# A change to a kernel

A Trainium2 kernel in raw Bass. Each change is traced through the code before it is run; then its result is given, and at the end why.

## The inputs

From the reference program:

~~~python
D_MODEL = 1024
BATCH = 1
SEQ = 256
DEPTH = 1
DEC_BATCH = 1
DEC_SEQ = 1024
PAST_LEN = 128
GLA_HEADS = 4
GLA_DK = D_MODEL // 8
GLA_DV = D_MODEL // 4
GLA_QK_W = GLA_HEADS * GLA_DK
GLA_V_W = GLA_HEADS * GLA_DV
GLA_RANK = 16
GLA_TAU = 16.0
GLA_CHUNK = 64
DILATED_GROUPS = ((128, 1), (512, 4), (2048, 16))
N_GROUPS = len(DILATED_GROUPS)
ATT_HEADS = 4
ATT_HD = 128
ATT_W = N_GROUPS * ATT_HEADS * ATT_HD
ATT_OUT_W = ATT_HEADS * ATT_HD
ATT_QBLOCK = 64
NEG_INF = -1e30
D_FF = 4 * D_MODEL
PLE_DIM = 256
RMS_EPS = 1e-6
IN_SIZES = (GLA_QK_W, GLA_QK_W, GLA_V_W, GLA_V_W, GLA_RANK, GLA_RANK,
            ATT_W, ATT_W, ATT_W, D_MODEL, D_MODEL)
D_IN = sum(IN_SIZES)
kernel_name = "hybrid_gla_dilated_attn_encoder"
_drawn_inputs = setup_inputs
def setup_inputs(seed: int = 0) -> dict:
    key = jax.random.key(seed)
    ks = jax.random.split(key, 24)
    f32 = jnp.float32
    def nrm(k, shape, scale):
        return jax.random.normal(k, shape, f32) * scale
    def gain(k, shape):
        return 1.0 + 0.05 * jax.random.normal(k, shape, f32)
    return {
        "x_prompt": nrm(ks[0], (BATCH, SEQ, D_MODEL), 1.0),
        "x_sample": nrm(ks[1], (DEC_BATCH, DEC_SEQ, D_MODEL), 1.0),
        "p_prompt": nrm(ks[2], (DEPTH, BATCH, SEQ, PLE_DIM), 1.0),
        "p_sample": nrm(ks[3], (DEPTH, DEC_BATCH, DEC_SEQ, PLE_DIM), 1.0),
        "norm_mix_g": gain(ks[4], (D_MODEL,)),
        "w_in": nrm(ks[5], (D_MODEL, D_IN), D_MODEL ** -0.5),
        "gla_wa2_f": nrm(ks[6], (GLA_RANK, GLA_QK_W), GLA_RANK ** -0.5),
        "gla_ba_f": nrm(ks[7], (GLA_QK_W,), 0.1),
        "gla_wa2_b": nrm(ks[8], (GLA_RANK, GLA_QK_W), GLA_RANK ** -0.5),
        "gla_ba_b": nrm(ks[9], (GLA_QK_W,), 0.1),
        "gla_norm_g": gain(ks[10], (GLA_DV,)),
        "attn_qnorm_g": gain(ks[11], (N_GROUPS, ATT_HD)),
        "attn_knorm_g": gain(ks[12], (N_GROUPS, ATT_HD)),
        "w_branch_a": nrm(ks[13], (GLA_V_W, D_MODEL), GLA_V_W ** -0.5),
        "w_branch_b": nrm(ks[14], (ATT_OUT_W, D_MODEL), ATT_OUT_W ** -0.5),
        "w_out": nrm(ks[15], (D_MODEL, D_MODEL), D_MODEL ** -0.5),
        "norm_mlp_g": gain(ks[16], (D_MODEL,)),
        "w_mlp1": nrm(ks[17], (D_MODEL, D_FF), D_MODEL ** -0.5),
        "w_mlp2": nrm(ks[18], (D_FF, D_MODEL), D_FF ** -0.5),
        "norm_ple_g": gain(ks[19], (D_MODEL,)),
        "w_ple_gate": nrm(ks[20], (D_MODEL, D_MODEL), D_MODEL ** -0.5),
        "w_ple_proj": nrm(ks[21], (PLE_DIM, D_MODEL), PLE_DIM ** -0.5),
    }
def setup_inputs(seed=0):
    import zlib
    import numpy as np
    out = dict(_drawn_inputs(seed))
    spreads = {}
    factors = {'gla_ba_f': 5.698,
     'gla_ba_b': 5.756,
     'gla_norm_g': 3.433,
     'attn_qnorm_g': 8.0,
     'attn_knorm_g': 8.0,
     'norm_ple_g': 26.935}
    for name, (base, spread) in spreads.items():
        noise = np.random.default_rng([zlib.crc32(name.encode()), seed]).standard_normal(out[name].shape)
        drawn = base * np.exp(spread * noise) if base else spread * noise
        out[name] = __import__('jax').numpy.asarray(drawn.astype(out[name].dtype))
    for name, factor in factors.items():
        out[name] = (out[name] * factor).astype(out[name].dtype)
    return out
~~~

## The kernel

This version passes the check below. Parts that the changes do not touch are left out, as marked.

~~~python
from contextlib import ExitStack
import concourse.bass as bass
from concourse import mybir
ALU = mybir.AluOpType
ACT = mybir.ActivationFunctionType
F32 = mybir.dt.float32
FR = mybir.dt.float32r
U8 = mybir.dt.uint8
I32 = mybir.dt.int32
P = 128
MAP_BYTES = 212832
EPS = 1e-6
MASKED = 1e32
class Chain:
    def __init__(self):
        self.n, self.base = 0, 0
    def value(self):
        self.n += 1
        return self.base + self.n + 1
    def enter(self, i, per):
        self.before, self.per, self.n = self.n, per, 0
        self.base = self.base + self.before + i * per
# ... lines 23 to 25 left out
def encoder(nc, a, out_p, out_s):
    D = a["x_sample"].shape[2]
    TS, TP = a["x_sample"].shape[1], a["x_prompt"].shape[1]
    T = TS + TP
# ... lines 30 to 32 left out
    DK, DV = 128, 256
# ... lines 34 to 48 left out
    N_HEAD = 1
# ... lines 50 to 59 left out
    with ExitStack() as ctx:
# ... lines 61 to 67 left out
        ROW = T * 4
# ... lines 69 to 72 left out
        O_WORK = O_RAW + 4096
        O_SMALL = O_WORK + 18 * ROW
        def at(name, shape, dt, off):
            return nc.alloc_sbuf_tensor_at(name, shape, dt, offset=base + off)
        act_hi = at("act_hi", [P, KT, T], FR, 0)
        act_lo = at("act_lo", [P, KT, T], FR, O_HLO)
        w_hi = at("w_hi", [P, 2, 1024], FR, O_WHI)
        w_lo = at("w_lo", [P, 2, 1024], FR, O_WLO)
# ... lines 81 to 83 left out
        ar = work[:, 6:18, :]
# ... lines 85 to 87 left out
        sq_parts = at("sq_parts", [P, 2, T], FR, O_WORK + 6 * ROW)
        oq_parts = at("oq_parts", [P, T], FR, O_WORK + 12 * ROW)
        ob_hi = at("ob_hi", [P, 4, T], FR, O_WORK)
        ob_lo = at("ob_lo", [P, 4, T], FR, O_WORK + 4 * ROW)
        merged = work[:, 8:16, :]
        xres = work[:, 0:8, :]
        p_hi = at("p_hi", [P, 2, T], FR, O_WORK + 14 * ROW)
        p_lo = at("p_lo", [P, 2, T], FR, O_WORK + 16 * ROW)
        x_pieces = at("x_pieces", [P, 16, 4, 320], FR, 0)
        x_m4 = at("x_m4", [P, 4, 2, 2, 320], FR, O_WORK + 8 * ROW)
        x_m2 = at("x_m2", [P, 4, 2, 2, 320], FR, O_WORK + 12 * ROW)
        x_pieces_f = at("x_pieces_f", [P, 16, 4, 320], F32, 0)
        x_m4_f = at("x_m4_f", [P, 4, 2, 2, 320], F32, O_WORK + 8 * ROW)
        work_r = at("work_r", [P, 18, T], FR, O_WORK)
        raw_1 = at("raw_1", [P, 1024], F32, O_WHI)
        ring = [at(f"ring{r}", [P, 2, 512], FR, off) for r, off in enumerate((O_WLO, O_WHI + 4096, O_WLO + 4096))]
# ... lines 104 to 110 left out
        op_tiles = [at("op0", [P, 8, 640], FR, O_WORK + 8 * ROW)[:], at("op1", [P, 8, 640], FR, O_WORK + 12 * ROW)[:],
                    at("op2", [P, 8, T], FR, 0)[:, :, 640:T], at("op3", [P, 8, T], FR, 8 * ROW)[:, :, 640:T]]
# ... lines 113 to 124 left out
        shared = pos[0]
        pr = at("pr", [P, 2, 256], F32, shared)
        prt = at("prt", [P, 2, 256], F32, shared + 2048)
        bias_w = at("bias_w", [P, 256], F32, shared + 4096)
        bias_b = at("bias_b", [P, P], F32, shared + 5120)
        amat = at("amat", [P, 2, P], F32, shared)
        kdn = at("kdn", [P, 2, 2, P], F32, shared + 1024)
        state = at("state", [P, 2, 2, DV], F32, shared + 3072)
        x_next = at("x_next", [P, T], F32, shared)
        pos[0] = shared + 7168
        dist_w = small("dist_w", [P, 256])
        dist_2 = small("dist_2", [P, P])
        dist_8 = small("dist_8", [P, P])
# ... lines 138 to 143 stand in the diff
        lowrank = small("lowrank", [96, T], FR)
        wa2 = small("wa2", [96, 2, DK], FR)
        ba = small("ba", [P, 2])
        st = small("st", [P, 2 * BLK])
        wa2_raw = at("wa2_raw", [P, DK], F32, pos[0])
        st_t = small("st_t", [2 * BLK, P])
# ... lines 150 to 162 left out
        eps = small("eps", [P, 1])
# ... lines 164 to 168 left out
        bank = [banks[:, i, :] for i in range(8)]
# ... lines 170 to 199 left out
        pool_own, dve_own, act_own = sem("pool_own"), sem("dve_own"), sem("act_own")
# ... lines 201 to 212 left out
        sq_low, sq_ready, ss_done, ln_done, r_ready, qk_ready = (
            sem("sq_low"), sem("sq_ready"), sem("ss_done"), sem("ln_done"), sem("r_ready"), sem("qk_ready"))
        sq_made, sq_folded = sem("sq_made"), sem("sq_folded")
        vt_done, vn_ready = sem("vt_done"), sem("vn_ready")
        scores_done, max_done, exp_done = sem("scores_done"), sem("max_done"), sem("exp_done")
        prt_done, prt_read, pv_done, o_read = sem("prt_done"), sem("prt_read"), sem("pv_done"), sem("o_read")
        stt_done, stt_read, stat_stored = sem("stt_done"), sem("stt_read"), sem("stat_stored", 16)
# ... lines 220 to 233 left out
        osq_sum, osq_ready, oss_done, gate_ready, head_done, oa_stored = (
# ... lines 235 to 344 left out
                return flat.rearrange("p (j l) -> p j l", j=shaped.shape[1])
            return flat
        def x_row(e):
            return work[:, 17, :] if e else x_next[:]
        wb_row = (work[:, 1, :], work[:, 2, :], ar[:, 9, :])
        Y_ROW, B_ROW = (10, 2), (11, 7)
# ... lines 351 to 362 stand in the diff
        def gate_row(j):
            if j >= 4:
                return work[:, 4 + j, :]
            return x_next[:] if j % 2 else work[:, 12, :]
        def staging(j):
            return work[:, 12 if j >= 4 and j % 2 else 13, :]
# ... lines 369 to 861 left out
        def _(pe):
# ... lines 863 to 866 left out
            def steps(slot, c, k0, k1, kt, hi, lo, out=None, first=True, column=lambda k: k):
                t0, tw = CHUNKS[c]
                out = bank[c][:, 0:tw] if out is None else out
                for k in range(k0, k1):
# ... lines 871 to 875 left out
                    mm = nc.tensor.matmul(out, wl, rh, start=False, stop=k == kt - 1, skip_group_check=True)
                return mm
# ... lines 878 to 883 left out
            def transposed_x(c, k0, k1):
                for k in range(k0, k1):
# ... lines 886 to 890 left out
                    for i, t in enumerate(range(*X_TILES[c])):
                        mm = nc.tensor.transpose(bank[3 + q % 5][:, i * P:i * P + P], x_in[:, t, k * P:k * P + P],
                                                 ident[:])
                    mm.then_inc(x_tr, 1)
            def low_rank(c, k0, k1):
# ... lines 896 to 902 left out
                for k in range(k0, k1):
                    nc.tensor.matmul(out, w_hi[:, 0, k * P + 32:k * P + 96], act_hi[:, k, t0:t0 + tw],
                                     start=k == 0, stop=False, skip_group_check=True)
                    mm = nc.tensor.matmul(out, w_hi[:, 0, k * P:k * P + 64], act_lo[:, k, t0:t0 + tw],
                                          start=False, stop=k == KT - 1, skip_group_check=True)
                if k1 == KT:
                    mm.then_inc(mm_done, 1)
# ... lines 910 to 916 left out
            transposed_x(2, 0, 4)
            low_rank(1, 0, 3)
            transposed_x(2, 4, KT)
            low_rank(1, 3, KT)
            low_rank(2, 0, KT)
            pe.wait_ge(const_dve, 2)
# ... lines 923 to 940 stand in the diff
                    i = (4, 5, 9).index(tau)
                    if i == 0:
                        pe.wait_ge(evac, slab_chunks(N_HEAD + 3 * g + 3) + h * (3 * SLOTS) + 1)
                        pe.wait_ge(prt_read, 10 * u + 1)
                    elif i == 1:
                        pe.wait_ge(o_read, 10 * u + 1)
                    else:
                        pe.wait_ge(vn_ready, 3 * u + 2)
                    for m in range(4 * i, min(4 * i + 4, BLK)):
                        mm = nc.tensor.transpose(bank[6 if i == 1 else 5][:, (m % 4) * P:(m % 4 + 1) * P],
                                                 vz[:, m * P:m * P + P], ident[:])
                    mm.then_inc(vt_done, 1)
                b, at_ = divmod(tau - T_BLOCK, BSTEP)
                if at_ == 0 and 0 <= b < BLK:
                    if b == 0:
                        pe.wait_ge(qk_ready, 2 * u + 3)
                    if b >= 2:
                        pe.wait_ge(max_done, 10 * u + b)
# ... lines 959 to 964 left out
                if at_ == 1 and 1 <= b <= BLK:
# ... lines 966 to 971 left out
                    for i, (m, c0) in enumerate(pieces(g, b)):
                        mm = nc.tensor.transpose(bank[5][:, i * P:i * P + P], pr[:, b % 2, c0:c0 + P], ident[:])
                    mm.then_inc(prt_done, 1)
                b, at_ = divmod(tau - T_BLOCK - 8, BSTEP)
                if at_ == 0 and 0 <= b < BLK:
# ... lines 977 to 980 left out
                    for i, (m, c0) in enumerate(pc):
                        mm = nc.tensor.matmul(bank[6][:, 0:P], ar[:, 2, m * P:m * P + P],
                                              prt[:, b % 2, i * P:i * P + P], start=i == 0, stop=i == len(pc) - 1)
                    mm.then_inc(pv_done, 1)
                if tau == T_STAT and g < 2:
                    pe.wait_ge(exp_done, 10 * u + 11)
                    nc.tensor.transpose(bank[7][0:2 * BLK, 0:P], st[:, 0:2 * BLK], ident[:]).then_inc(stt_done, 1)
            def gla_steps(h, tick):
                if tick in T_LR:
                    d = T_LR.index(tick)
                    if d == 0:
                        pe.wait_ge(wa2_split, 2 * h + 3)
                        pe.wait_ge(stt_read, 2 * h + 3)
# ... lines 994 to 996 left out
                    for c, (t0, tw) in enumerate(CHUNKS):
                        mm = nc.tensor.matmul(bank[(3, 4, 7)[c]][:, 0:tw], wa2[:, d, :],
                                              lowrank[:, t0:t0 + tw], start=True, stop=True)
                    mm.then_inc(lr_done, 1)
                if tick in T_VT:
# ... lines 1002 to 1007 left out
                    for q in range(4):
                        src = z[:, 0 if q % 2 else 5, :]
                        tile = 2 * i + q // 2
                        mm = nc.tensor.transpose(bank[5 + i % 2][:, q * P:q * P + P], src[:, tile * P:tile * P + P],
                                                 ident[:])
                    mm.then_inc(gvt_done, 1)
# ... lines 1014 to 1048 left out
                if at_ == 1:
# ... lines 1050 to 1057 left out
                    for d, tile in ((0, j), (1, jb)):
                        for v in range(2):
                            mm = nc.tensor.matmul(bank[6 + d][:, v * P:v * P + P], state[:, d, j % 2, v * P:v * P + P],
# ... lines 1061 to 1065 left out
            for h in range(H):
                for tick in range(24 * SLOTS):
# ... lines 1068 to 1072 left out
                    mm = steps((N_HEAD + t) % 2, c, k, k + 1, KT, act_hi, act_lo)
# ... lines 1074 to 1084 left out
            def column_sums(row):
                for c, (t0, tw) in enumerate(CHUNKS):
                    mm = nc.tensor.matmul(bank[3 + c][:, 0:tw], ones[:], row[:, t0:t0 + tw],
                                          start=True, stop=True, skip_group_check=True)
                return mm
            def out_tile(i, e, last):
                n = N_C2 + e + 2 * i
                xt = x_row(e).rearrange("p (n d) -> p n d", d=P)
                def transposed_x_in():
                    pe.wait_ge(xn_loaded[e], 32 * i + 32)
                    pe.wait_ge(xt_read, 6 * i + 3 * e + 1)
                    for c, (t0, tw) in enumerate(CHUNKS):
                        for q in range(tw // P):
                            mm = nc.tensor.transpose(bank[3 + c][:, q * P:q * P + P], xt[:, t0 // P + q, :], ident[:])
# ... lines 1099 to 1118 left out
            def s_product(g):
# ... lines 1120 to 1140 left out
                if unsplit(g):
                    for a in range(4):
                        pe.wait_ge(xs_sum, X_SUMS.index((m, a)) + 2)
                        for j in range(2):
                            mm = nc.tensor.matmul(bank[2 * (g % 4) + j][:, 0:320], ring_f[(g + 1) % 3][:, a * P:a * P + P],
                                                  x_sum_at(m, a)[:, j, :], start=a == 0, stop=a == 3, skip_group_check=True)
                elif i == 0:
                    for a in range(4):
                        pe.wait_ge(xs_low, X_LOWS.index((m, a)) + 2)
                        for j in range(2):
                            mm = part(a, j)
                else:
                    for j in range(2):
                        for a in range(4):
                            mm = part(a, j)
# ... lines 1156 to 1172 left out
            def transposed_p(i):
                if i == 0:
                    pe.wait_ge(p_loaded, 64)
                for q in range(4):
                    e, m = divmod(4 * i + q, NT)
                    mm = nc.tensor.transpose(bank[i][:, q * P:q * P + P], work[:, 16 + e, m * P:m * P + P], ident[:])
                mm.then_inc(p_tr, 1)
            def v_product(h):
# ... lines 1181 to 1193 left out
                for j in range(2):
                    out = bank[2 * p + j][:, 0:320]
                    for a in range(4):
# ... lines 1197 to 1200 left out
                        mm = nc.tensor.matmul(out, wl, xh, start=False, stop=a == 3, skip_group_check=True)
# ... lines 1202 to 1217 left out
            def transposed_y(j, c):
                t0, tw = CHUNKS[c]
                pe.wait_ge(y_ready, 3 * j + c + 2)
                for q in range(tw // P):
                    mm = nc.tensor.transpose(bank[y_bank(j, c)][:, q * P:q * P + P],
                                             gate_row(j)[:, t0 + q * P:t0 + q * P + P], ident[:])
                mm.then_inc(yt_done, 1)
            def projected(half):
                n = N_P1 if half else N_P0
                pe.wait_ge(p_low, 6)
                for jt in range(4):
                    for c, (t0, tw) in enumerate(CHUNKS):
# ... lines 1230 to 1237 left out
                        mm = steps(w_slot(n), c, 0, 2, 2, p_hi, p_lo, column=lambda k: 4 * k + jt)
                        mm.then_inc(mm_done if jt == 3 else pp_done, 1)
# ... lines 1240 to 1265 left out
        def _(act):
            A = nc.scalar.activation
            own = Chain()
            def split_high(n, slot, width=1024):
                act.wait_ge(w_loaded, 16 * n + 32)
                act.wait_ge(mm_done, slab_chunks(n - 1) + 1)
                A(w_hi[:, slot, 0:width], w_raw[:, 0:width], ACT.Copy).then_inc(w_high, 1)
# ... lines 1273 to 1283 left out
            def x_highs(c, k0, k1):
                t0, tw = CHUNKS[c]
                for k in range(k0, k1):
                    q = c * KT + k
                    act.wait_ge(x_tr, q + 1)
                    A(act_hi[:, k, t0:t0 + tw], bank[3 + q % 5][:, 0:tw], ACT.Copy, scale=g_mix[:, k:k + 1]
# ... lines 1290 to 1297 left out
            A(w_hi[:, 0, :], w_raw[:], ACT.Copy).then_inc(w_high, 1)
# ... lines 1299 to 1302 left out
            A(w_hi[:, 1, :], w_raw[:], ACT.Copy).then_inc(w_high, 1)
            x_highs(2, 0, KT)
            act.wait_ge(const_dma, 80)
            for c, (t0, tw) in enumerate(CHUNKS):
# ... lines 1307 to 1309 left out
                A(ar[0:32, 2, t0:t0 + tw], bank[c][32:64, 0:tw], ACT.Copy).then_inc(lr_high, 1)
                act.wait_ge(x_norm, NT + c + 1)
                for r0 in (0, 64):
                    A(lowrank[r0:r0 + 32, t0:t0 + tw], ar[0:32, 3, t0:t0 + tw], ACT.Copy).then_inc(lr_high, 1)
# ... lines 1314 to 1316 left out
            def unit_steps(h, g, tau):
                u = 3 * h + g
                kz, qz = (z[:, 3 * (g % 2) + i, :] for i in range(2))
                if tau in (-40, -23):
                    e = int(tau == -23)
                    act.wait_ge(evac, slab_chunks(N_HEAD + 3 * g + 1 + e) + h * (3 * SLOTS) + 1)
                    if g == 0 and e == 0:
                        act.wait_ge(head_done, h + 1)
# ... lines 1325 to 1344 stand in the diff
                    c0, c1 = key_columns(g, b)
                    A(pr[:, b % 2, c0:c1], pr[:, b % 2, c0:c1], ACT.Exp, bias=st[:, b:b + 1], scale=-1.0,
                      accum_out=st[:, BLK + b:BLK + b + 1]).then_inc(exp_done, 1)
                b, at_ = divmod(tau - T_BLOCK - 6, BSTEP)
                if at_ == 0 and 0 <= b < BLK:
                    act.wait_ge(prt_done, 10 * u + b + 2)
                    if b >= 2:
                        act.wait_ge(pv_done, 10 * u + b)
                    w_ = P * len(pieces(g, b))
                    A(prt[:, b % 2, 0:w_], bank[5][:, 0:w_], ACT.Copy).then_inc(prt_read, 1)
            def gla_steps(h, tick):
                if tick == T_WA2:
                    act.wait_ge(head_loaded, 64 * (h + 1))
                    act.wait_ge(lr_done, 2 * h + 1)
                    for d, raw in enumerate((wa2_raw[32:64, :], wa2_raw[64:96, :])):
                        A(wa2[32:64, d, :], raw, ACT.Copy)
                        A(wa2[64:96, d, :], raw, ACT.Copy).then_inc(wa2_high, 1)
                if tick == T_CW + 1:
                    act.wait_ge(cexp_in, h + 2)
                    A(cw[:, 0:3, :], cw[:, 0:3, :], ACT.Exp).then_inc(cexp_out, 1)
                if tick in T_Y:
# ... lines 1366 to 1369 left out
                    for c, (t0, tw) in enumerate(CHUNKS):
                        ins = A(ar[:, Y_ROW[d], t0:t0 + tw], bank[(3, 4, 7)[c]][:, 0:tw], ACT.Identity, bias=ba[:, d:d + 1])
                    ins.then_inc(y_read, 1)
                if tick in T_EXP:
                    d = T_EXP.index(tick)
                    act.wait_ge(prep_d, 8 * h + d + 2)
                    A(ar[:, B_ROW[d], :], ar[:, B_ROW[d], :], ACT.Exp).then_inc(act_own, 1)
                    act.wait_ge(act_own, own.value())
                if tick == T_LN:
                    for d in range(2):
                        A(ar[:, B_ROW[d], :], ar[:, B_ROW[d], :], ACT.Ln, bias=ones[:, 0:1]).then_inc(prep_a, 1)
                if tick in T_DECAY:
                    d = T_DECAY.index(tick)
                    act.wait_ge(prep_d, 8 * h + 2 * d + 5)
                    if d == 0:
                        act.wait_ge(qk_ready, 6 * h + 7)
                    else:
                        act.wait_ge(ob_ready, h + 2)
                    A(ar[:, 3 * d, :], ar[:, Y_ROW[d], :], ACT.Exp, scale=1.0 / 16)
                    A(ar[:, 3 * d + 1, :], ar[:, Y_ROW[d], :], ACT.Exp, scale=-1.0 / 16).then_inc(prep_a, 1)
                    A(ebt[:, d, :], span[:, d, :], ACT.Exp, scale=1.0 / 16).then_inc(prep_a, 1)
                def decayed(j):
# ... lines 1392 to 1394 left out
                    A(kdn[:, j % 2, :, :], bank[3][:, 2 * P:4 * P].rearrange("p (d s) -> p d s", d=2), ACT.Copy
# ... lines 1396 to 1403 left out
                if tick == T_OUT + 12:
                    act.wait_ge(oss_done, 3 * h + 4)
                    for c, (t0, tw) in enumerate(CHUNKS):
                        A(ar[:, 10, t0:t0 + tw], bank[3 + c][:, 0:tw], ACT.Ln, bias=eps[:], scale=1.0 / DV).then_inc(act_own, 1)
                        act.wait_ge(act_own, own.value())
                    A(ar[:, 10, :], ar[:, 10, :], ACT.Exp, scale=-0.5).then_inc(gate_ready, 1)
# ... lines 1410 to 1415 left out
                if 0 <= j < 5 and at_ == 0:
# ... lines 1417 to 1419 left out
                    for d, tile in ((0, j), (1, NT - 1 - j)):
                        act.wait_ge(o_done, 20 * h + 2 * j + d + 2)
                        A(o_gla[:, :, tile * P:tile * P + P], bank[6 + d][:, 0:DV].rearrange("p (v t) -> p v t", v=2),
                          ACT.Copy).then_inc(go_copied, 1)
            start = own.base + own.n
            with act.Fori(0, H) as h:
                own.enter(h, 5)
                for tick in range(24 * SLOTS + 1):
                    t, r = divmod(tick, 24)
                    if tick % 8 == 0 and tick:
# ... lines 1430 to 1456 left out
                        for dst, src in parts:
                            ins = A(dst, src, ACT.Copy, scale=DK ** -0.5 if tt == 9 else 1.0)
# ... lines 1459 to 1730 left out
            for j in range(KT):
                n = N_G + j
                split_high(n + 1, w_slot(n + 1))
                if j == 0:
                    act.wait_ge(x1_ss, 5)
                    act.wait_ge(n_r, 2)
                    for c, (t0, tw) in enumerate(CHUNKS):
                        A(r_bc[:, t0:t0 + tw], bank[3 + c][:, 0:tw], ACT.Ln, bias=eps[:], scale=1.0 / D).then_inc(n_ln, 1)
                    act.wait_ge(n_ln, 4)
                    A(r_bc[:], r_bc[:], ACT.Exp, scale=-0.5).then_inc(n_r, 1)
# ... lines 1741 to 1751 left out
        def _(dve):
            v_ = nc.vector
            own = Chain()
            def split_low(n, slot, width=1024):
                dve.wait_ge(w_high, n + 2)
                v_.tensor_tensor(w_lo[:, slot, 0:width], w_raw[:, 0:width], w_hi[:, slot, 0:width].bitcast(F32),
                                 ALU.subtract).then_inc(w_split, 1)
# ... lines 1759 to 1763 left out
            def squares(t, before):
# ... lines 1765 to 1767 left out
                v_.tensor_tensor_reduce(out=x_sq2[:], in0=x_in[:, t, :], in1=x_in[:, t, :], scale=1.0, scalar=0.0,
                                        op0=ALU.mult, op1=ALU.add, accum_out=ssx[:, t:t + 1]).then_inc(x_sumsq_d, 1)
            def normed_x(g):
                dve.wait_ge(x_r, g + 1)
                for t in (2 * g, 2 * g + 1):
                    v_.tensor_scalar(x_in[:, t, :], x_in[:, t, :], rx[:, t:t + 1], None, ALU.mult).then_inc(x_norm, 1)
            def x_lows(c, k0, k1):
                t0, tw = CHUNKS[c]
                for k in range(k0, k1):
                    q = c * KT + k
                    dve.wait_ge(x_high, q + 1)
                    v_.scalar_tensor_tensor(out=act_lo[:, k, t0:t0 + tw], in0=bank[3 + q % 5][:, 0:tw],
                                            scalar=g_mix[:, k:k + 1], in1=act_hi[:, k, t0:t0 + tw].bitcast(F32),
                                            op0=ALU.mult, op1=ALU.subtract).then_inc(x_low, 1)
# ... lines 1782 to 1790 left out
            v_.tensor_tensor(lr_w[:, :, 64:96], lr[:, :, 32:64], lr_w[:, :, 32:64].bitcast(F32), ALU.subtract
# ... lines 1792 to 1802 left out
            v_.tensor_copy(ones_r[:], ar[:, 10, 0:P]).then_inc(dve_own, 1)
            dve.wait_ge(dve_own, own.value())
            dve.wait_ge(const_dma, 80)
            v_.tensor_scalar(g_k[:], g_k[:], -(P ** -0.5), None, ALU.mult).then_inc(const_dve, 1)
            for c, (t0, tw) in enumerate(CHUNKS):
# ... lines 1808 to 1810 left out
                v_.tensor_tensor(ar[0:32, 3, t0:t0 + tw], bank[c][0:32, 0:tw], ar[0:32, 2, t0:t0 + tw], ALU.add
                                 ).then_inc(x_norm, 1)
                dve.wait_ge(lr_high, 3 * c + 3)
                v_.tensor_tensor(lowrank[32:64, t0:t0 + tw], ar[0:32, 3, t0:t0 + tw], lowrank[0:32, t0:t0 + tw].bitcast(F32),
                                 ALU.subtract).then_inc(evac, 1)
            dve.wait_ge(const_pool, 2)
            def unit_steps(h, g, tau):
                u = 3 * h + g
                kz, qz = (z[:, 3 * (g % 2) + i, :] for i in range(2))
                if tau in (-37, -20):
# ... lines 1821 to 1831 stand in the diff
                    dve.wait_ge(dve_own, own.value())
                    if g:
                        v_.tensor_scalar(bias_b[:], dist_2[:], slope[:, g:g + 1], None, ALU.mult).then_inc(dve_own, 1)
                        dve.wait_ge(dve_own, own.value())
                if tau in (6, 7, 10):
                    i = (6, 7, 10).index(tau)
                    m0, m1 = 4 * i, min(4 * i + 4, BLK)
                    dve.wait_ge(vt_done, 3 * u + i + 2)
                    if i == 0 and g:
                        dve.wait_ge(pv_done, 10 * u + 1)
# ... lines 1842 to 1851 stand in the diff
                        dve.wait_ge(max_done, 10 * u + b + 1)
                        v_.tensor_scalar(bias_b[:], dist_8[:], slope[:, g:g + 1], None, ALU.mult).then_inc(dve_own, 1)
                        dve.wait_ge(dve_own, own.value())
                    dve.wait_ge(scores_done, 10 * u + b + 2)
                    if b == 0:
                        dve.wait_ge(stt_done, 2 * h + g + 1)
                        dve.wait_ge(prt_done, 10 * u + 1)
# ... lines 1859 to 1861 left out
                    bias = bias_b[:] if window(g, b) is None else bias_w[:, c0:c1]
# ... lines 1863 to 1866 left out
                    v_.tensor_tensor_reduce(out=pr[:, b % 2, c0:c1], in0=bank[3 + b % 2][:, 0:c1 - c0], in1=bias, scale=1.0,
                                            scalar=3e38, op0=ALU.add, op1=ALU.min, accum_out=st[:, b:b + 1]
                                            ).then_inc(max_done, 1)
                b, at_ = divmod(tau - T_BLOCK - 10, BSTEP)
# ... lines 1871 to 1874 left out
                if tau == T_STAT + 2 and g < 2:
                    dve.wait_ge(stt_done, 2 * h + g + 2)
                    dve.wait_ge(stat_stored, 128 * h + 16 * (0, 2)[g] + 16)
                    v_.tensor_copy(st_t[:], bank[7][0:2 * BLK, 0:P]).then_inc(stt_read, 1)
            def gla_steps(h, tick):
                if tick == T_WA2 + 1:
                    for d, r0 in enumerate((32, 64)):
                        dve.wait_ge(wa2_high, 2 * h + d + 2)
                        v_.tensor_tensor(wa2[0:32, d, :], wa2_raw[r0:r0 + 32, :], wa2[r0:r0 + 32, d, :].bitcast(F32),
                                         ALU.subtract).then_inc(wa2_split, 1)
                if tick == T_CW:
# ... lines 1886 to 1893 left out
                    v_.tensor_tensor(cw[:, 0:2, :], m.unsqueeze(1).broadcast_to([P, 2, NT]), cst[:, :, 0:2].rearrange("p n g -> p g n"),
                                     ALU.subtract).then_inc(dve_own, 1)
                    dve.wait_ge(dve_own, own.value())
                    v_.tensor_tensor(cw[:, 2, :], m, st[:, 0:BLK], ALU.subtract).then_inc(cexp_in, 1)
                if tick == T_CW + 3:
                    dve.wait_ge(cexp_out, h + 2)
                    m = cw[:, 3, :]
                    v_.tensor_tensor(cst[:, :, 2:4], cst[:, :, 2:4], cw[:, 0:2, :].rearrange("p g n -> p n g"), ALU.mult).then_inc(dve_own, 1)
                    dve.wait_ge(dve_own, own.value())
                    v_.tensor_tensor(lsum[:], st[:, BLK:2 * BLK], cw[:, 2, :], ALU.mult).then_inc(dve_own, 1)
                    dve.wait_ge(dve_own, own.value())
                    v_.tensor_tensor(m, cst[:, :, 2], cst[:, :, 3], ALU.add).then_inc(dve_own, 1)
                    dve.wait_ge(dve_own, own.value())
                    v_.tensor_tensor(m, m, lsum[:], ALU.add).then_inc(dve_own, 1)
# ... lines 1908 to 1910 left out
                    v_.tensor_tensor(cw[:, 0:3, :], cw[:, 0:3, :], m.unsqueeze(1).broadcast_to([P, 3, NT]),
                                     ALU.mult).then_inc(cw_ready, 1)
                if tick in T_ABS:
# ... lines 1914 to 1916 left out
                    v_.scalar_tensor_tensor(out=ar[:, B_ROW[d], :], in0=y, scalar=-1.0, in1=y,
                                            op0=ALU.mult, op1=ALU.min).then_inc(prep_d, 1)
                if tick in T_SCAN:
# ... lines 1920 to 1923 left out
                    v_.scalar_tensor_tensor(out=y, in0=y, scalar=0.0, in1=b, op0=ALU.min, op1=ALU.subtract
# ... lines 1925 to 1927 left out
                    v_.tensor_tensor_scan(b[:, way], ar[:, 8, way], y[:, way], 0.0, ALU.mult, ALU.add).then_inc(prep_d, 1)
# ... lines 1929 to 1932 left out
                    v_.tensor_tensor(rel, b, b[:, :, mid:mid + 1].broadcast_to([P, NT, P]), ALU.subtract).then_inc(dve_own, 1)
                    dve.wait_ge(dve_own, own.value())
                    here, then = (slice(0, NT - 1), slice(1, NT)) if d == 0 else (slice(1, NT), slice(0, NT - 1))
                    v_.tensor_tensor(span[:, d, here], rel[:, here, end], b[:, then, mid], ALU.add).then_inc(prep_d, 1)
                if tick == T_COMBINE:
                    dve.wait_ge(wb_loaded, 48 * h + 48)
                    for g in range(3):
                        for o, w in zip(tokens(ar[:, 3 + g, :]), query_order(wb_row[g])):
                            v_.tensor_tensor(o, o, w, ALU.mult).then_inc(dve_own, 1)
                            dve.wait_ge(dve_own, own.value())
                    v_.tensor_tensor(ar[:, 3, :], ar[:, 3, :], ar[:, 4, :], ALU.add).then_inc(dve_own, 1)
                    dve.wait_ge(dve_own, own.value())
                    v_.tensor_tensor(ar[:, 9, :], ar[:, 3, :], ar[:, 5, :], ALU.add).then_inc(ob_ready, 1)
# ... lines 1946 to 1950 left out
                if tick in T_QK:
                    d = T_QK.index(tick)
                    dve.wait_ge(prep_a, 6 * h + 2 * d + 4)
                    for r, zrow in ((3 * d, 4), (3 * d + 1, 3)):
                        v_.tensor_tensor(ar[:, r, :], ar[:, r, :], z[:, zrow, :], ALU.mult).then_inc(dve_own, 1)
                        dve.wait_ge(dve_own, own.value())
                if tick == T_KEND:
                    dve.wait_ge(prep_a, 6 * h + 7)
                    for d in range(2):
                        v_.tensor_tensor(ar[:, 3 * d + 2, :].rearrange("p (t l) -> p t l", l=P),
                                         ar[:, 3 * d + 1, :].rearrange("p (t l) -> p t l", l=P),
                                         ebt[:, d, :].unsqueeze(2).broadcast_to([P, NT, P]), ALU.mult).then_inc(prep_d, 1)
# ... lines 1963 to 1968 left out
                if tick == T_OUT + 3:
                    dve.wait_ge(osq_ready, 2 * h + 3)
                    v_.tensor_tensor(ar[:, 10, :], ar[:, 10, :], ar[:, 11, :], ALU.add).then_inc(dve_own, 1)
                    dve.wait_ge(dve_own, own.value())
                    v_.tensor_tensor(ar[0:64, 10, :], ar[0:64, 10, :], ar[64:P, 10, :], ALU.add).then_inc(dve_own, 1)
# ... lines 1974 to 1977 left out
                    v_.tensor_tensor(oq_parts[64:P, :], ar[0:64, 10, :], oq_parts[0:64, :].bitcast(F32), ALU.subtract
                                     ).then_inc(osq_sum, 1)
                if tick == T_OUT + 6:
                    for v in range(2):
                        dve.wait_ge(gate_ready, 3 * h + v + 2)
                        v_.tensor_tensor(ar[:, v, :], ar[:, v, :], z[:, 1 + v, :], ALU.mult).then_inc(dve_own, 1)
                        dve.wait_ge(dve_own, own.value())
                        v_.scalar_tensor_tensor(out=ar[:, v, :], in0=o_gla[:, v, :], scalar=g_gla[:, v:v + 1],
                                                in1=ar[:, v, :], op0=ALU.mult, op1=ALU.mult).then_inc(dve_own, 1)
                        dve.wait_ge(dve_own, own.value())
                if tick == T_OUT + 15:
                    dve.wait_ge(gate_ready, 3 * h + 4)
                    v_.tensor_tensor(o_gla[:, 0, :], ar[:, 0, :], ar[:, 10, :], ALU.mult).then_inc(dve_own, 1)
                    dve.wait_ge(dve_own, own.value())
                    v_.tensor_tensor(o_gla[:, 1, :], ar[:, 1, :], ar[:, 10, :], ALU.mult).then_inc(head_done, 1)
# ... lines 1993 to 1995 left out
                if 0 <= j < NT:
                    if at_ == 1:
                        for d in range(2):
# ... lines 1999 to 2006 left out
                            if (d, j) in ((0, TS // P - 1), (1, TP // P - 1)):
                                ins = v_.memset(after, 0.0)
                            else:
                                ins = v_.scalar_tensor_tensor(out=after, in0=before, scalar=ebt[:, d, tile:tile + 1],
                                                              in1=bank[4 + d][:, 0:DV], op0=ALU.mult, op1=ALU.add)
                            ins.then_inc(s_ready, 1)
# ... lines 2013 to 2015 left out
                if 5 <= j < NT and at_ == 0:
                    for d, tile in ((0, j), (1, NT - 1 - j)):
                        dve.wait_ge(o_done, 20 * h + 2 * j + d + 2)
                        if j == 5:
                            dve.wait_ge(go_copied, 10 * h + 11)
                        o = o_gla[:, :, tile * P:tile * P + P]
                        v_.tensor_tensor(o, bank[6 + d][:, 0:DV].rearrange("p (v t) -> p v t", v=2), o, ALU.add
# ... lines 2023 to 2029 stand in the diff
                for tick in range(24 * SLOTS):
                    t, r = divmod(tick, 24)
                    if r == 2:
                        split_low(N_HEAD + t + 1 + h * SLOTS, (N_HEAD + t + 1) % 2)
                    for g in range(3):
                        unit_steps(h, g, tick - 24 * (3 + 3 * g))
                    gla_steps(h, tick)
            own.leave(H, start)
            for j in range(REST):
                split_low(N_REST + j + 1, (N_REST + j + 1) % 2)
                if j == REST - 2:
                    for k in range(4):
                        dve.wait_ge(c_high, k + 2)
                        v_.tensor_tensor(ob_lo[:, k, :], work[:, 4 + k, :], ob_hi[:, k, :].bitcast(F32), ALU.subtract
                                         ).then_inc(c_low, 1)
            q = 4
            for c, (t0, tw) in enumerate(CHUNKS):
                for k in range(KT):
                    q += 1
                    dve.wait_ge(c_high, q + 1)
                    v_.tensor_tensor(act_lo[:, k, t0:t0 + tw], merged[:, k, t0:t0 + tw],
                                     act_hi[:, k, t0:t0 + tw].bitcast(F32), ALU.subtract).then_inc(c_low, 1)
            M_HIGH = ([(0, k) for k in range(KT - 1)] + [(1, k) for k in range(KT - 1)] + [(0, KT - 1)]
                      + [(2, k) for k in range(KT - 1)] + [(1, KT - 1), (2, KT - 1)])
            def merged_low(c, k):
                t0, tw = CHUNKS[c]
                dve.wait_ge(m_high, M_HIGH.index((c, k)) + 2)
                v_.tensor_tensor(act_lo[:, k, t0:t0 + tw], merged[:, k, t0:t0 + tw],
                                 act_hi[:, k, t0:t0 + tw].bitcast(F32), ALU.subtract).then_inc(m_low, 1)
            def gated_product(j, e, c):
# ... lines 2060 to 2063 left out
                v_.tensor_tensor(gate, bank[c][:, 0:tw], gate, ALU.mult).then_inc(evac, 1)
                if e == 1:
                    dve.wait_ge(evac, slab_chunks(n + 1) + c + 2)
                    both = merged[:, bass.ds(j, 1), t0:t0 + tw].rearrange("p o t -> p (o t)")
                    v_.tensor_tensor(both, work[:, 16, t0:t0 + tw], gate, ALU.add).then_inc(m_done, 1)
# ... lines 2069 to 2094 left out
            def norm_low(k, side, count):
                part = slice(640 * side, 640 * side + 640)
                dve.wait_ge(n_high, count + 2)
                v_.scalar_tensor_tensor(out=act_lo[:, k, part], in0=xres[:, k, part], scalar=g_ple[:, k:k + 1],
                                        in1=act_hi[:, k, part].bitcast(F32), op0=ALU.mult, op1=ALU.subtract
                                        ).then_inc(n_low, 1)
            def piece_sum(m, a):
                (k0, f0), (k1, f1) = x_rows(m, a)
                op = ALU.add if m in (1, 7, 6) else ALU.subtract
                v_.tensor_tensor(x_sum_at(m, a), h_half(k0, f0), h_half(k1, f1), op).then_inc(xs_sum, 1)
            def piece_low(m, a):
# ... lines 2106 to 2108 left out
                v_.tensor_tensor(lo, src, hi.bitcast(F32), ALU.subtract).then_inc(xs_low, 1)
            def weight_sum(g):
# ... lines 2111 to 2118 left out
                v_.tensor_tensor(ring_f[(g + 1) % 3][:].rearrange("p (a n) -> p a n", n=P), raw_part(*parts[0]),
                                 raw_part(*parts[1]), ALU.subtract if m in (7, 6) else ALU.add).then_inc(sw_sum, 1)
# ... lines 2121 to 2209 left out
            def turned_sum(i, q):
# ... lines 2211 to 2219 left out
                if m == 5:
                    ins = v_.tensor_tensor(t_row(i, 5), b12, b11, ALU.subtract)
                elif m == 7:
                    ins = v_.tensor_tensor(b12, b22, b12, ALU.subtract)
                elif m == 6:
                    dve.wait_ge(t_sum, 4 * i + 3)
                    ins = v_.tensor_tensor(t_row(i, 6), b12, b11, ALU.add)
                else:
                    dve.wait_ge(t_sum, 4 * i + 4)
                    ins = v_.tensor_tensor(t_row(i, 4), b21, t_row(i, 6), ALU.subtract)
# ... lines 2230 to 2445 left out
~~~

## The check

Each version is built for the chip and then run in the instruction-level simulator with its race detector on. The run must end, and the outputs must be finite and agree with the reference within bounds. A version can fail by a data race, a semaphore race, a deadlock, NaN or inf, wrong values, a read of memory that it has not written, or a refusal by the build. The simulator fills memory that was never written with NaN and refuses most reads of bytes that still belong to an earlier tile.

## Change 1, to the kernel above

~~~diff
--- before.py
+++ after.py
@@ -138,6 +138,7 @@
         ident = small("ident", [P, P])
         ones_r = small("ones_r", [P, P], FR)
         ones = ones_r[:].bitcast(F32)
+        halves_r = at("halves_r", [P, P], FR, shared + 5632)
         mask_b = small("mask_b", [P, P], U8)
         r_bc = at("r_bc", [P, T], F32, pos[0])
         x_next_r = at("x_next_r", [P, T], FR, shared)
@@ -351,12 +352,12 @@
         carry = ar[:, 8, :].rearrange("p (c l) -> p c l", l=P)
         keyvals = work[:, 12:14, :].rearrange("p a t -> p (a t)").rearrange("p (n v) -> p n v", v=DV)
         o_gla = ar[:, 8:10, :]
-        T_BLOCK, BSTEP = 6, 4
+        T_BLOCK, BSTEP = 11, 4
         T_WA2 = 100
         T_STAT = T_BLOCK + BSTEP * BLK
         T_LR, T_Y, T_ABS, T_EXP, T_LN = (268, 275), (272, 280), (274, 282), (277, 285), 286
         T_SCAN, T_DECAY, T_QK, T_KEND = (292, 313), (314, 328), (328, 335), 341
-        T_CW, T_COMBINE = 264, 283
+        T_CW, T_COMBINE = 269, 283
         T_VT, T_VN = (322, 325, 330, 334, 337), (327, 328, 334, 340, 341)
         T_GLA, GSTEP = 352, 6
         T_OUT = T_GLA + GSTEP * NT
@@ -923,18 +924,14 @@
             def unit_steps(h, g, tau):
                 u = 3 * h + g
                 kz, qz, vz = (z[:, (3 * (g % 2)) + i, :] for i in range(3))
-                if tau in (-22, -10):
-                    e = int(tau == -10)
-                    pe.wait_ge(sq_low, 2 * u + e + 2)
-                    if e == 0:
-                        if g == 0:
-                            pe.wait_ge(head_done, h + 1)
-                        pe.wait_ge(stt_read, 2 * h + g + 1)
-                        pe.wait_ge(max_done, 10 * u + 1)
-                    else:
-                        pe.wait_ge(ln_done, 2 * u + 2)
+                if tau == -9:
+                    pe.wait_ge(sq_low, 2 * u + 3)
+                    if g == 0:
+                        pe.wait_ge(head_done, h + 1)
+                    pe.wait_ge(stt_read, 2 * h + g + 1)
+                    pe.wait_ge(max_done, 10 * u + 1)
                     for c, (t0, tw) in enumerate(CHUNKS):
-                        mm = nc.tensor.matmul(bank[(3, 4, 7)[c]][:, 0:tw], ones_r[:], sq_parts[:, e, t0:t0 + tw],
+                        mm = nc.tensor.matmul(bank[(3, 4, 7)[c]][:, 0:tw], halves_r[:], sq_parts[:, 0, t0:t0 + tw],
                                               start=True, stop=True)
                     mm.then_inc(ss_done, 1)
                 if tau in (4, 5, 9):
@@ -1325,20 +1322,16 @@
                     act.wait_ge(qk_ready, 2 * u + 1)
                     act.wait_ge(sq_low, 2 * u + e + 1)
                     A(ar[:, 11, :], (kz, qz)[e], ACT.Square).then_inc(sq_made, 1)
-                if tau in (-34, -17):
-                    e = int(tau == -17)
-                    act.wait_ge(sq_folded, 2 * u + e + 2)
-                    A(sq_parts[0:64, e, :], ar[0:64, 11, :], ACT.Copy).then_inc(sq_ready, 1)
-                if tau in (-18, -8):
-                    e = int(tau == -8)
-                    act.wait_ge(ss_done, 2 * u + e + 2)
+                if tau in (-31, -15):
+                    e = int(tau == -15)
+                    act.wait_ge(sq_folded, 4 * u + 2 * e + 3)
+                    A(sq_parts[64 * e:64 * e + 32, 0, :], ar[0:32, 11, :], ACT.Copy).then_inc(sq_ready, 1)
+                if tau == -7:
+                    act.wait_ge(ss_done, u + 2)
                     for c, (t0, tw) in enumerate(CHUNKS):
-                        ins = A(ar[:, e, t0:t0 + tw], bank[(3, 4, 7)[c]][:, 0:tw], ACT.Ln, bias=eps[:], scale=1.0 / P)
-                    ins.then_inc(ln_done, 1)
-                if tau == -7:
-                    act.wait_ge(ln_done, 2 * u + 3)
-                    for e in range(2):
-                        A(ar[:, e, :], ar[:, e, :], ACT.Exp, scale=-0.5).then_inc(r_ready, 1)
+                        A(ar[:, 1, t0:t0 + tw], bank[(3, 4, 7)[c]][:, 0:tw], ACT.Ln, bias=eps[:], scale=1.0 / P).then_inc(ln_done, 1)
+                    act.wait_ge(ln_done, 3 * u + 4)
+                    A(ar[:, 1, :], ar[:, 1, :], ACT.Exp, scale=-0.5).then_inc(r_ready, 1)
                 b, at_ = divmod(tau - T_BLOCK - 2, BSTEP)
                 if at_ == 0 and 0 <= b < BLK:
                     act.wait_ge(max_done, 10 * u + b + 2)
@@ -1821,11 +1814,20 @@
                     e = int(tau == -20)
                     dve.wait_ge(sq_made, 2 * u + e + 2)
                     v_.tensor_tensor(ar[0:64, 11, :], ar[0:64, 11, :], ar[64:P, 11, :], ALU.add).then_inc(sq_folded, 1)
-                if tau in (-31, -14):
-                    e = int(tau == -14)
+                    dve.wait_ge(sq_folded, 4 * u + 2 * e + 2)
+                    v_.tensor_tensor(ar[0:32, 11, :], ar[0:32, 11, :], ar[32:64, 11, :], ALU.add).then_inc(sq_folded, 1)
+                if tau == -12 and g == 0:
+                    dve.wait_ge(head_done, h + 1)
+                    for p0 in (0, 64):
+                        v_.tensor_copy(halves_r[p0:p0 + 64, p0:p0 + 64], ones[p0:p0 + 64, p0:p0 + 64])
+                        v_.tensor_scalar(halves_r[p0:p0 + 64, 64 - p0:P - p0], ones[p0:p0 + 64, 0:64], 0.0, None, ALU.mult
+                                         ).then_inc(dve_own, 1)
+                        dve.wait_ge(dve_own, own.value())
+                if tau in (-28, -12):
+                    e = int(tau == -12)
                     dve.wait_ge(sq_ready, 2 * u + e + 2)
-                    v_.tensor_tensor(sq_parts[64:P, e, :], ar[0:64, 11, :], sq_parts[0:64, e, :].bitcast(F32), ALU.subtract
-                                     ).then_inc(sq_low, 1)
+                    v_.tensor_tensor(sq_parts[64 * e + 32:64 * e + 64, 0, :], ar[0:32, 11, :],
+                                     sq_parts[64 * e:64 * e + 32, 0, :].bitcast(F32), ALU.subtract).then_inc(sq_low, 1)
                 if tau == -6:
                     dve.wait_ge(max_done, 10 * u + 1)
                     v_.tensor_scalar(bias_w[:], dist_w[:], slope[:, g:g + 1], None, ALU.mult).then_inc(dve_own, 1)
@@ -1842,10 +1844,13 @@
                     v_.tensor_copy(ar[:, 2, m0 * P:m1 * P], bank[6 if i == 1 else 5][:, 0:(m1 - m0) * P]
                                    ).then_inc(vn_ready, 1)
                 if tau == -3:
+                    dve.wait_ge(r_ready, u + 2)
                     for e, (zz, gain) in enumerate(((kz, g_k), (qz, g_q))):
-                        dve.wait_ge(r_ready, 2 * u + e + 2)
-                        v_.scalar_tensor_tensor(out=zz, in0=zz, scalar=gain[:, g:g + 1], in1=ar[:, e, :],
-                                                op0=ALU.mult, op1=ALU.mult).then_inc(qk_ready, 1)
+                        for p0 in (0, 64):
+                            ins = v_.scalar_tensor_tensor(out=zz[p0:p0 + 64, :], in0=zz[p0:p0 + 64, :],
+                                                          scalar=gain[p0:p0 + 64, g:g + 1], in1=ar[64 * e:64 * e + 64, 1, :],
+                                                          op0=ALU.mult, op1=ALU.mult)
+                        ins.then_inc(qk_ready, 1)
                 b, at_ = divmod(tau - T_BLOCK - 1, BSTEP)
                 if at_ == 0 and 0 <= b < BLK:
                     if g == 2 and b == 8:
@@ -2023,7 +2028,7 @@
                                          ).then_inc(go_added, 1)
             start = own.base + own.n
             with dve.Fori(0, H) as h:
-                own.enter(h, 48)
+                own.enter(h, 50)
                 dve.wait_ge(head_done, h + 1)
                 v_.tensor_copy(slope[:], slopes[:, bass.ds(3 * h, 3)]).then_inc(dve_own, 1)
                 dve.wait_ge(dve_own, own.value())
~~~

### Trace

1. Hunks, in order.
 - Adds `halves_r`, [P, P] FR, at `shared + 5632`.
 - `T_BLOCK` 6→11 and `T_CW` 264→269; `T_STAT` follows.
 - PE: two column-sum passes become one at tau -9, with `halves_r` and `sq_parts[:, 0]`, banks 3, 4, 7.
 - ACT: the high part becomes 32 rows at partition 64e (tau -31, -15); one Ln/Exp pass at -7 into `ar[:, 1]`; `ss_done`, `ln_done` and `r_ready` are recounted.
 - DVE: a second fold, the `halves_r` build, and a low part at 64e+32 (tau -28, -12).
 - DVE: the normalisation at -3 is split into partition halves.
 - `own.enter(h, 50)`.

2. Where does `halves_r` lie? `shared + 5632` to 6144. `bias_b` covers 5120 to 5632, `x_next` and `x_next_r` 0 to 5120, `prt` 2048 to 4096. Only `state` (3072 to 7168) overlaps: d=1 starts at 5120, slot 0 runs to 6144, so the bytes are `state[:, 1, 0, 128:256]`. `bias_b` already sits on the other half of that slot. The region's end, `pos[0] = shared + 7168`, is unchanged, so space does not grow.

3. Can the `halves_r` build collide with the previous head's `state`? The build is at g=0, tau -12, tick 60, after `dve.wait_ge(head_done, h + 1)`. PE's uses of `state` end in outputs that DVE awaits with `o_done`, before DVE's own `head_done`. For h=0 the wait passes at the semaphores' apparent start of 1, with no earlier state use shown. Ordered.
 In the other direction, PE last reads `halves_r` for g=2 at tick 216-9=207. It increments `ss_done`, ACT then increments `r_ready`, and DVE waits `r_ready` at tick 213. The state steps start near `T_GLA` = 352. The lines that initialise state are partly left out, but DVE's recurrence comes after that chain.

4. Are all bytes of `halves_r` written? p0=0: rows 0..63, columns 0..63 copied from ones, columns 64..127 become 0. p0=64: rows 64..127, columns 64..127 copied, `64 - p0:P - p0` = 0..63 zeroed. The result is block-diagonal ones. `tensor_copy` carries no increment, but the `tensor_scalar` behind it does and is awaited; VectorE's queue is strict FIFO, as the Trainium skill's PSUM page states. PE waits `sq_low >= 2u+3`, whose second increment is issued after the build at the same tau -12. For g=1, 2 the contents persist: nothing printed writes 5632..6144 between ticks 60 and 213. `ones` is written before the loop and awaited by `dve_own`.

5. Chain count: the loop over p0 runs twice, one `dve_own` increment and one `own.value()` each, only for g==0. That adds 2 per head, 48→50. The extra fold increments `sq_folded`, not `dve_own`. The count agrees.

6. `sq_folded`, from 1, four per unit. u=0, e=0: first fold →2, DVE waits 4u+2e+2 = 2; second →3, ACT waits 3. e=1: 4 and 5, waits 4 and 5. u=5, e=1: first fold reaches 1+20+3=24, wait 24; then 25, ACT waits 25. u=11, e=1: 48 and 49, waits 48 and 49. The fold read-after-write on DVE has its wait, which the VectorE page demands. The low-part subtraction reads the second fold's result after `sq_ready`, which ACT increments after seeing both folds. `sq_ready` and `sq_low` stay at two per unit, so 2u+e+2 and 2u+3 hold. ACT's Square for e=1 (-23) waits `sq_low >= 2u+2`, so e=0's low part (-28) has finished reading row 11.

7. Layout of `sq_parts[:, 0]`: k high 0..31, k low 32..63, q high 64..95, q low 96..127. All 128 partitions are written before PE reads. Multiplied by the blocks, output partitions 0..63 hold the k sum and 64..127 the q sum: each of 32 folded rows holds four squares, so 128 in total. `scale=1.0 / P` is right.

8. `sq_parts` row 0 is `ar[:, 0]`, row 1 is `ar[:, 1]`. Is row 0 overwritten early? ACT writes unit u+1's high part at -31, prior tau 41; it saw `ss_done` for u at -7, after PE's read. DVE's low part comes after `r_ready` of u. `ar[:, 1]` is written by Ln at -7; its last reader, DVE at -3 of the previous unit, is covered by ACT's `qk_ready >= 2u+1` at -40. Across heads ACT waits `head_done`. All closed.

9. New counts: `ss_done` one per unit, wait u+2. `ln_done` three per unit, wait 3u+4: u=0 gives 4, u=5 gives 19, u=11 gives 37. `r_ready` one per unit, wait u+2. `qk_ready` increments once per e, two per unit, so the printed 2u+1, 2u+3 and 6h+7 stand. PE's removed `ln_done` wait guarded bank reuse between the two passes; there is now one pass.

10. Banks 3, 4, 7 at -9: PE waits `max_done >= 10u+1` (scores of the previous unit read) and `stt_read >= 2h+g+1` (bank 7 read). For g=0 it waits `head_done`. Next use: scores b=0 at tau 11 after `qk_ready >= 2u+3`, behind ACT's Ln reads.

11. Normalisation: k uses `ar[0:64, 1]`, q uses `ar[64:128, 1]`, each for both halves of zz. Inputs start in different quadrants when p0 and 64e differ. The VectorE page warns of a hang. Here e=0/p0=64 has in0 in quadrant 2, in1 in 0; the next one's in0 is in quadrant 0, so it is held, and the pointer-scalar clause holds it too. e=1/p0=0 is an A; p0=64 behind it has in0 in quadrant 2, held again. The page also says the compiler back end refuses differing starts of SBUF inputs for this op and `tensor_tensor`; is that met? The passing code has `ar[0:64, 11, :], ar[64:P, 11, :]` in a `tensor_tensor`, named in the same rule, and it was built, so that refusal does not operate in this check. The second fold is an A with in1 in quadrant 1. Its successor varies by tick, but the first fold, printed in the same form, had the same exposure.

12. Timing shift, g=2 (base tick 216): last max at tau 48 = 264, exp 265, `T_CW` = 269, ACT's Exp 270, DVE's `T_CW + 3` = 272 reads the sums. Last PE transpose 268, pv 271, `o_read` 273, combine 283. `T_LR` at 268 follows the max at 264; its wait for bank 7, `stt_read >= 2h+3`, is printed and the waits behind it are left out, as are the waits of `T_Y`, where row 2 is written at 280 after pv at 271. For g<2, `T_STAT` = 51 and its read 53 precede the next unit's -9, prior tau 63. Unit g's last scores are at 119+72g, before slab 3g+6 starts near 144+72g and refills its z rows.

13. Deadlock? The chain runs -40 ACT, -37 DVE, -31 ACT, -28 DVE, -23 ACT, -20 DVE, -15 ACT, -12 DVE, -9 PE, -7 ACT, -3 DVE: each wait's producer has an earlier tick. No cycle.

14. Nothing fails in the printed lines. The riskiest new access is `halves_r` over `state`; `dve.wait_ge(head_done, h + 1)` closes it on entry, and `dve.wait_ge(r_ready, u + 2)` on exit. What remains is hidden lines that depend on the shifted ticks and the mixed-quadrant operands. The forecast is that the version passes.

Verdict before the run: it passes the check (chance of passing: 82 in 100).

### Result

The version failed with a data race.

~~~text
RaceCondition: Serialization hazard (Vector (DVE) instruction with SBUF inputs in different quadrants then Vector (DVE) read through the second SBUF read interface): the earlier instruction is DVE instruction #62 and engine DVE is only synchronized with DVE instructions through #61 when the current instruction issues; the earlier instruction's two SBUF tensor inputs start in different quadrants (groups of 32 partitions), the current one has two SBUF tensor inputs or may run in a two-port perf mode (trn2: and reads a quadrant of the earlier one's second input), and the engine does not wait until it is empty before any instruction after the earlier one, the current one included: it can hang.
Earlier instruction:
I-20337 : DVE TensorTensor wait:S[sq_folded]>=R[DVE_tmp_20334] out=[dt.float32@work_54_set+21760:[[23040, 32], [1, 1280]]] in=[dt.float32@work_54_set+21760:[[23040, 32], [1, 1280]], dt.float32@work_54_set+759040:[[23040, 32], [1, 1280]]] op=AluOpType.add  update:S[sq_folded]++1
Current instruction:
I-20339 : DVE TensorCopy wait:S[head_done]>=R[DVE_tmp_20289] out=[dt.float32r@halves_r_99_set:[[128, 64], [1, 64]]] in=[dt.float32@ones_r_98_set:[[128, 64], [1, 64]]] 
~~~

## Trying a fix

The message names a stall hazard between two DVE instructions. The earlier, I-20337 (#62), is the change's second fold: `ar[0:32, 11, :]` starts in quadrant 0 and `ar[32:64, 11, :]` in quadrant 1. The current one, I-20339, is the first copy into `halves_r`. It may run in a two-port mode and reads partitions 0 to 63, so it touches quadrant 1. Both start reads and writes in quadrant 0, so nothing holds the copy, and its `head_done` wait covers no fold; DVE is synchronized only through #61. Step 11 named this operand pair but wrongly took the first fold's exposure (quadrants 2 and 3) as cover. DVE must wait on the second fold's own increment, `4 * u + 2 * e + 3`. Placed behind the fold, that covers every successor. The other mixed pairs, at -3 and in the e=1 low part, are followed by held instructions.

~~~diff
--- before.py
+++ after.py
@@ -1817,4 +1817,5 @@
                     dve.wait_ge(sq_folded, 4 * u + 2 * e + 2)
                     v_.tensor_tensor(ar[0:32, 11, :], ar[0:32, 11, :], ar[32:64, 11, :], ALU.add).then_inc(sq_folded, 1)
+                    dve.wait_ge(sq_folded, 4 * u + 2 * e + 3)
                 if tau == -12 and g == 0:
                     dve.wait_ge(head_done, h + 1)
~~~

The wait empties DVE of both folds before any later read. It uses an increment already issued on DVE, so it adds no cycle, no `dve_own` count and no space. The e=1 low part is itself a mixed pair, but writes at partition 96, so a following output in another quadrant is held. The mixed products at -3 are held by their alternating input quadrants. A likely remaining risk is a left-out wait that depends on the shifted `T_BLOCK` or `T_CW`. Chance of passing: 77 in 100.

The patched version passed the check.

The pass bears out that a DVE wait on the second fold's own increment, `4 * u + 2 * e + 3`, removes the reported hazard; the patched version was not run on a chip. It cures the fault and keeps the whole change. The wait stands behind the second fold for both `e` in every unit, while the message reports only the pair at the `halves_r` build; the run does not show that the other places needed it. The claims about held successors at -3 and behind the low part fit the pass but were not tested alone.

## Why change 1 failed

The deciding rule is the VectorE page's: behind an instruction with two SBUF inputs in different quadrants, a later one that reads a quadrant of its second input through the second interface can hang, unless a wait on the earlier one or an explicit DRAIN comes between, or an instruction after it, the later one included, is held. Before the change, the first fold's next printed DVE work at g=0, e=1 was the low part at -14. Its `sq_ready` wait followed ACT's wait on `sq_folded`. The page's trn2 model, like the message, says that the second fold and the `halves_r` copy can hang; no chip run shows it.

The trace in hindsight. Step 11 went wrong. It had the rule and called the second fold an A, then closed with "Its successor varies by tick, but the first fold, printed in the same form, had the same exposure." The successor was never looked up. Ticks 52 and 60, with `split_low` at 50 and 74, give that neighbour at g=0: the first `halves_r` copy.

The wait that the change did add, `dve.wait_ge(sq_folded, 4 * u + 2 * e + 2)`, covers the first fold and not the second. Step 6 counted it correctly, but for the read-after-write between the folds.

Step 3 used the `head_done` wait for the `state` overlap, which is a different question. Step 5's count of 50 stands in the patched version, since the added wait needs no new increment. Step 14's "Nothing fails in the printed lines" falls with step 11, although its last sentence but one did list the mixed-quadrant operands as a remaining risk.

To carry over. When a change adds a VectorE instruction with two SBUF inputs starting in different quadrants, find the VectorE instructions that follow it. On trn2, each is safe behind a wait on it, an explicit DRAIN or a held instruction, itself included, or if it reads no quadrant of the earlier second input through the second interface.
